# A change to a kernel

A Trainium2 kernel in raw Bass. Each change is traced through the code before it is run; then its result is given, and at the end why.

## The inputs

From the reference program:

~~~python
D_MODEL = 1024
BATCH = 1
SEQ = 256
DEPTH = 1
DEC_BATCH = 8
DEC_SEQ = 4
PAST_LEN = 2048
PAGE_SIZE = 128
MIX_DIM = D_MODEL
RWKV_DIM = MIX_DIM // 2
HEAD_DIM = 64
RWKV_HEADS = RWKV_DIM // HEAD_DIM
CONV_DIM = MIX_DIM - RWKV_DIM
CONV_WIDTH = 31
DECAY_LORA = 64
AAA_LORA = 64
GATE_LORA = 128
VRES_LORA = 32
SHIFT_DIM = 3 * RWKV_DIM + DECAY_LORA + AAA_LORA + GATE_LORA
PROJ_DIM = SHIFT_DIM + 2 * CONV_DIM
N_EXPERTS = 32
TOP_K = 4
D_FF = D_MODEL
SWIGLU_LIMIT = 7.0
SWIGLU_ALPHA = 1.702
EXPERT_BLOCK = 128
LN_EPS = 1e-5
GN_EPS = 64e-5
DEEPNORM_ALPHA = (2 * DEPTH) ** 0.25
DEEPNORM_BETA = (8 * DEPTH) ** -0.25
kernel_name = "rwkv7_conformer_conv_moe_deepnorm_adaln_step"
~~~

The reference program's inputs, by name, type and shape:

~~~text
x_prompt: float32 [1, 256, 1024]
x_sample: float32 [8, 4, 1024]
state_wkv: float32 [1, 8, 8, 64, 64]
state_shift: float32 [1, 8, 1792]
state_conv: float32 [1, 8, 30, 512]
c_prompt: float32 [1, 1024]
c_sample: float32 [8, 1024]
w_in: float32 [1, 1024, 2816]
tm_mu: float32 [1, 1792]
w0: float32 [1, 512]
w2: float32 [1, 64, 512]
a0: float32 [1, 512]
a2: float32 [1, 64, 512]
g2: float32 [1, 128, 512]
v0: float32 [0, 512]
v1: float32 [0, 512, 32]
v2: float32 [0, 32, 512]
k_k: float32 [1, 512]
k_a: float32 [1, 512]
r_k: float32 [1, 8, 64]
lnx_g: float32 [1, 512]
lnx_b: float32 [1, 512]
conv_w: float32 [1, 31, 512]
conv_b: float32 [1, 512]
conv_ln_g: float32 [1, 512]
conv_ln_b: float32 [1, 512]
w_out: float32 [1, 1024, 1024]
ada_w: float32 [1, 1024, 6144]
ada_b: float32 [1, 6144]
ln1_g: float32 [1, 1024]
ln1_b: float32 [1, 1024]
ln2_g: float32 [1, 1024]
ln2_b: float32 [1, 1024]
router_w: float32 [1, 1024, 32]
router_b: float32 [1, 32]
w_gu: float32 [1, 32, 1024, 2048]
b_gu: float32 [1, 32, 2048]
w_dn: float32 [1, 32, 1024, 1024]
b_dn: float32 [1, 32, 1024]
~~~

## The kernel

This version passes the check below. Parts that the changes do not touch are left out, as marked.

~~~python
from contextlib import ExitStack
import concourse.bass as bass
from concourse import mybir
F32 = mybir.dt.float32
I32 = mybir.dt.int32
U32 = mybir.dt.uint32
ALU = mybir.AluOpType
ACT = mybir.ActivationFunctionType
AX = mybir.AxisListType.X
P = 128
D = 1024
KD = D // P
NPR = 256
NB, NT = 8, 4
NS = NB * NT
N = NPR + NS
TILES = [(0, P), (P, P), (NPR, NS)]
H, HD = 8, 64
CH = 4
SH = 14
ZB = 22
EXT = 1 + NPR + NB * (1 + NT)
TAPS = 31
PC = TAPS - 1 + NPR
SC = TAPS - 1 + NT
UW = PC + NB * SC
L = 32
E = 32
FF = D
C = 64
MAXIT = E + (N * 4) // (C + 1)
END_BANKS = [0, 3, 4, 5, 6, 7]
ALPHA = 2.0 ** 0.25
C0 = 0.6065306597126334
WB = 6
NORM_STEPS = [("stats", 0), ("stats", 1), ("factors", 0), ("stats", 2), ("factors", 1), ("out", 0), ("factors", 2),
              ("out", 1), ("out", 2)]
LN_EPS, GN_EPS = 1e-5, 64e-5
LIMIT, SWI = 7.0, 1.702
def columns(*widths):
    at, table = 0, {}
    for name, width in widths:
        table[name] = at
        at += width
    return table, at
PAR, NPAR = columns(("mu", SH), ("w0", CH), ("a0", CH), ("kk", CH), ("ka", CH), ("rk", CH), ("lg", CH), ("lb", CH),
                    ("cw", CH * TAPS), ("cb", CH), ("cg", CH), ("cbt", CH), ("adab", 2 * KD))
CST, NCST = columns(("ident", P), ("tri", 2 * P), ("low", P), ("tri_s", 2 * NS), ("low_s", NS), ("scan", N),
                    ("head", P), ("c512", P), ("sel", P + NS), ("before", P), ("ones", P),
                    ("slot", C), ("bmask", NB), ("item", MAXIT + 1))
def rounds(t):
    return 4 if t < 2 else 1
def psum_units():
    names = ["modT"] + [f"z{b}" for b in range(ZB)]
    names += [f"{x}{b}" for x in "wag" for b in range(CH)] + [f"kk{b}" for b in range(CH)] + ["row0"]
    names += [f"rk{b}" for b in range(CH)] + ["row1"]
    names += [f"{x}tok{t}" for t in range(3) for x in "bkva"]
    for t in range(3):
        names += [f"G{t}_{h}" for h in range(H)] + [f"A{t}_{g}" for g in range(2)]
        for m in range(1, rounds(t) + 1):
            names += [f"N{t}_{m}_{g}" for g in range(2)]
            if m < rounds(t):
                names += [f"NT{t}_{m}_{g}" for g in range(2)]
            names += [f"TT{t}_{m}_{g}" for g in range(2)]
        names += [f"W{t}", f"ZA{t}", f"ZV{t}"]
        if t < 2:
            for q in range(4):
                names += [f"U{t}_{q}_0", f"U{t}_{q}_1", f"Y{t}_{q}_0", f"Y{t}_{q}_1", f"S{t}_{q}"]
        else:
            names += ["UY0", "UY1", "Us"] + [f"Ss{b}" for b in range(CH)]
        names += [f"Y{t}"]
    names += [f"gm{b}" for b in range(CH)] + ["cm"] + [f"gv{b}" for b in range(CH)] + ["cv"]
    for t in range(3):
        names += [f"{x}_{t}_{j}" for x in ("g1", "mix") for j in range(2)]
    for t in range(3):
        names += [f"{x}_{t}_{j}" for x in ("sc2", "sh2") for j in range(2)]
        names += [f"hT{t}_{j}" for j in range(2)] + [f"lg{t}"]
    names += ["rank0", "rank1", "rank2", "count", "gt0", "gt1", "gt2"]
    return {n: (i % 8, i // 8) for i, n in enumerate(names)}
class Counted:
    def __init__(self, eng, step):
        self.eng, self.step, self.n = eng, step, {}
    def __call__(self, ins, sem=None, wait=True):
        sem = self.step if sem is None else sem
        self.n[sem.name] = self.n.get(sem.name, 0) + 1
        ins.then_inc(sem, 1)
        if wait:
            self.eng.wait_ge(sem, self.n[sem.name])
def build(nc, io):
    unit = psum_units()
    with ExitStack() as ctx:
        def sem(name):
            return ctx.enter_context(nc.semaphore(name))
        arena = ctx.enter_context(nc.sbuf_tensor("arena", [P, 53000], F32))
        cumi = ctx.enter_context(nc.sbuf_tensor("cumi", [P, E + 1], I32))
        item_i = ctx.enter_context(nc.sbuf_tensor("item_i", [P, MAXIT + 1], I32))
        top_i = ctx.enter_context(nc.sbuf_tensor("top_i", [P, 3, 8], U32))
        slot_i = ctx.enter_context(nc.sbuf_tensor("slot_i", [P, 12], U32))
        ps = ctx.enter_context(nc.psum_tensor("ps", [P, 8, 512], F32))
        y_dram = nc.dram_tensor("y_slots", (MAXIT * C, D), F32, kind="Internal").ap()
        res_dram = nc.dram_tensor("residual", (3, P, D), F32, kind="Internal").ap()
        gate2_dram = nc.dram_tensor("gate2_rows", (9, 2, 512), F32, kind="Internal").ap()
        def at(off, *shape):
            n = 1
            for s in shape:
                n *= s
            a = arena[:, off:off + n]
            if len(shape) == 2:
                a = a.rearrange("p (a b) -> p a b", a=shape[0])
            if len(shape) == 3:
                a = a.rearrange("p (a b c) -> p a b c", a=shape[0], b=shape[1])
            return a
        W = CH * N
        gu = [at(16384, KD, 2 * FF), at(0, KD, 2 * FF)]
        dn = at(32768, KD, D)
        o = 40960
        par = at(o, NPAR)
        o += NPAR
        cst = at(o, NCST)
        o += NCST
        h2 = at(o, 3, D)
# ... lines 122 to 143 left out
        assert o + 3072 <= 53000
        hT = at(0, KD, N)
        zs = at(2304, SH, EXT)
        zm = at(6462, SH, N)
        ue = at(10560, CH, UW)
        cat = at(12800, KD, N)
        rows = at(15104, 2, 512)
        adab = at(16128, 2, 512)
        aT, gate, kp, EI, bonus, bt, kt = [at(17152 + i * W, CH, N) for i in range(7)]
        usg, lact, YT, ysq, yrs = bonus, kt, kp, bt, kt
        AR = at(25216, CH, 2, N)
# ... lines 155 to 164 left out
        dprev = at(32128, N)
        cs, cT, modT = at(32416, KD, 9), at(32488, KD, 9), at(32560, 16, 9)
        ST, STd = at(16128, CH, HD), at(16384, CH, HD)
        zero = h2[:, 2, 0:512]
        cvp = h2[:, 0:2, :].rearrange("p a b -> p (a b)")[:, 0:W].rearrange("p (c n) -> p c n", c=CH)
        ada_buf = [at(32768 + i * 4096, KD, 512) for i in range(2)]
        win_buf = [at(25216 + i * 1024, KD, P) for i in range(WB)]
        w_out = at(32768, KD, D)
        lora = at(moe0 + 512, 2, 512)
        shift_in = at(moe0, SH, NB)
# ... lines 175 to 178 left out
        oh, mk, lgt, Gd, ohs = at(11264, 12, E), at(11648, 3, E), at(11744, 3, E), at(11840, 3, E), at(moe0 + 2 * FF, 12, E)
        rw, rb, h2T = at(12288, KD, E), at(12544, E), at(moe0, KD, N)
        stats = small[:, 320:356].rearrange("p (t a b) -> p t a b", t=3, a=2)
        mv, rstd, nmr = small[:, 356:362].rearrange("p (t a) -> p t a", t=3), small[:, 362:365], small[:, 365:368]
        top_v, idxf, e4, esum = small[:, 20:28], small[:, 28:36], small[:, 36:40], small[:, 40:41]
        cnt, npf, npt, cumf = small[:, 48:80], small[:, 80:112], small[:, 112:144], small[:, 144:177]
        sidx, slotv = small[:, 180:192], small[:, 192:288]
        yg, fr = at(0, 12, D), at(12288, 3, D)
        fx, fg, fln, bdn, g2r = at(16384, 3, D), at(19456, 3, D), at(22528, 2, D), at(24576, D), at(25600, 2, 512)
        dgate = at(26624, 12, P)
        def c_(name, w, n=P, p0=0):
            return cst[p0:p0 + n, CST[name]:CST[name] + w]
        def p_(name, i):
            return par[:, PAR[name] + i:PAR[name] + i + 1]
        ident = c_("ident", P)
        def smp(a):
            return a.rearrange("p (b t) -> p b t", b=NB)
        filled = [sem(f"bank{b}_filled") for b in range(8)]
        emptied = [sem(f"bank{b}_emptied") for b in range(8)]
        (sum_ready, norm_ready, normed, gate2_ready, gate2_read, dgate_ready, prod_done, router_in, zero_ready, ring_free, var_ready, root_ready, params_in, x_in, rows_in, ada_used, states_in, lora_in, wkv_in, wout_in, tail_in, moe_in, csig_ready, cs_ready,
         h_ready, zm_ready, tanh_ready, gsig_ready, u_ready, sq_ready, rk_ready, cum_ready, exp_ready, tilde_ready,
         st_ready, tt0_ready, zr_ready, um_ready, conv_done, ysq_ready, yc_ready, cvc_ready, cvsq_ready, cvn_ready,
         cvsg_ready, cat_ready, x1_ready, h2_ready, delta_ready, e4_ready, mask_ready, gd_ready, shift_ready,
         table_ready, stored, spilled, vstep, astep) = [sem(n) for n in (
             "sum_ready norm_ready normed gate2_ready gate2_read dgate_ready conv_products router_in zero_ready ring_free var_ready root_ready params_in x_in rows_in ada_used states_in lora_in wkv_in wout_in tail_in moe_in csig_ready cs_ready "
             "h_ready zm_ready tanh_ready gsig_ready u_ready sq_ready rk_ready cum_ready exp_ready tilde_ready "
             "st_ready tt0_ready zr_ready um_ready conv_done ysq_ready yc_ready cvc_ready cvsq_ready cvn_ready "
             "cvsg_ready cat_ready x1_ready h2_ready delta_ready e4_ready mask_ready gd_ready shift_ready "
             "table_ready stored spilled vector_step scalar_step").split()]
        ada_in = [sem(f"ada_in{i}") for i in range(2)]
        win_in = [sem(f"win_in{i}") for i in range(WB)]
        gu_in = [[sem(f"gu{s}_in{c}") for c in range(4)] for s in range(2)]
        dn_in = [sem(f"dn_in{c}") for c in range(2)]
        (slot_ready, pick_ready, sel_ready, gathered, rows_read, tokens_turned, hTe_ready, gu_done, gate_ready, lin_ready, sig_ready, prod_ready, act_ready,
         act_turned, actT_ready, dn_done, y_out, y_stored, final_in, bias_ready, out_ready, fstep) = [
             sem(n) for n in ("slot_ready pick_ready sel_ready gathered rows_read tokens_turned hTe_ready gu_done gate_ready lin_ready sig_ready "
                              "prod_ready act_ready act_turned actT_ready dn_done y_out y_stored final_in bias_ready "
                              "out_ready final_step").split()]
        rowsg_in = [sem(f"rows_gathered{t}") for t in range(3)]
        def evicted(eng, name):
            b, i = unit[name]
            eng.wait_ge(emptied[b], i + 1)
        def arrived(eng, name):
            b, i = unit[name]
            eng.wait_ge(filled[b], i + 1)
            return ps[:, b, :]
        def read(ins, name):
            ins.then_inc(emptied[unit[name][0]], 1)
            return name
        block = ctx.enter_context(nc.Block())
        @block.sync
        def _(sp):
            sp.dma_start(cst, io["cst"]).then_inc(params_in, 16)
            sp.dma_start(par, io["par"]).then_inc(params_in, 16)
            sp.dma_start(cT, io["cT"]).then_inc(params_in, 16)
            sp.dma_start(hT, io["xT"]).then_inc(x_in, 16)
            def load_ada(n):
                if n >= 2:
                    if n - 2 in (3, 7):
                        arrived(sp, {3: "modT", 7: "row0"}[n - 2])
                    else:
                        sp.wait_ge(ada_used, n - 1 - (n > 5) - (n > 9))
                sp.dma_start(ada_buf[n % 2], io["ada"][n]).then_inc(ada_in[n % 2], 16)
            for n in range(4):
                load_ada(n)
            for b in range(ZB):
                if b >= WB:
                    arrived(sp, f"z{b - WB}")
                sp.dma_start(win_buf[b % WB], io["win"][b]).then_inc(win_in[b % WB], 16)
                if b == WB - 1:
                    load_ada(4)
                    load_ada(5)
                    sp.dma_start(lora, io["lora"]).then_inc(lora_in, 16)
                    sp.dma_start(shift_in, io["shiftT"]).then_inc(states_in, 16)
                    sp.dma_start(ue[:, :, 0:TAPS - 1], io["conv0"]).then_inc(states_in, 16)
                    for c in range(CH):
                        sp.dma_start(ue[:, c, PC:UW].rearrange("p (b s) -> p b s", b=NB)[:, :, 0:TAPS - 1],
                                     io["convs"][:, c, :, :]).then_inc(states_in, 16)
            for j in range(4):
                sp.dma_start(adab[32 * j:32 * j + 9, :, :], io["adab_rows"][j]).then_inc(rows_in, 16)
            sp.wait_ge(zero_ready, 1)
            for j in range(2):
                sp.dma_start(y_dram[E * C:MAXIT * C, 512 * j:512 * j + 512].rearrange("(p a) n -> p a n", p=64),
# ... lines 262 to 269 left out
            for n in range(6, 12):
                load_ada(n)
            arrived(sp, "row1")
            sp.dma_start(w_out, io["w_out"]).then_inc(wout_in, 16)
            evicted(sp, "row1")
            for j in range(2):
                sp.dma_start(gate2_dram[:, j, :], rows[32 * (2 + j):32 * (2 + j) + 9, 1, :]).then_inc(spilled, 16)
            evicted(sp, "vtok2")
            sp.dma_start(ST0, io["wkvT"]).then_inc(wkv_in, 16)
            evicted(sp, "S1_3")
            sp.dma_start(io["wkv_p"], ST).then_inc(stored, 16)
# ... lines 281 to 285 left out
            for t, (a, n) in enumerate(TILES):
                sp.dma_start(xin[0:n, t, :], io["x"][a:a + n, :]).then_inc(tail_in, 16)
            for i in range(2):
                sp.dma_start(lnp[:, i, :], io["ln"][i:i + 1, :].to_broadcast([P, D])).then_inc(tail_in, 16)
            sp.dma_start(rw, io["rw"]).then_inc(tail_in, 16)
            sp.dma_start(rb[0:1, :], io["rb"]).then_inc(tail_in, 16)
            wg, wd = io["w_gu"], io["w_dn"]
            def load_gu(s, e, chunks=range(4)):
                for c in chunks:
                    sp.dma_start(gu[s][:, 2 * c:2 * c + 2, :],
                                 wg[bass.ds(e, 1), 256 * c:256 * c + 256, :].rearrange("e (k p) n -> p (e k) n", p=P)
                                 ).then_inc(gu_in[s][c], 16)
            def load_dn(e):
                for c in range(2):
                    sp.dma_start(dn[:, 4 * c:4 * c + 4, :],
                                 wd[bass.ds(e, 1), 512 * c:512 * c + 512, :].rearrange("e (k p) n -> p (e k) n", p=P)
                                 ).then_inc(dn_in[c], 16)
# ... lines 303 to 308 left out
            arrived(sp, "lg2")
            sp.dma_start(b_gu[0:E, :], io["b_gu"]).then_inc(moe_in, 16)
            sp.wait_ge(spilled, 16 * 5)
            load_gu(1, 1, (0, 1, 3))
# ... lines 313 to 334 left out
                sp.dma_start(fln[:, i, :], io["ln"][2 + i:3 + i, :].to_broadcast([P, D])).then_inc(final_in, 16)
            sp.dma_start(bdn[0:E, :], io["b_dn"]).then_inc(final_in, 16)
            for t, (a, n) in enumerate(TILES):
                sp.wait_ge(out_ready, t + 1)
                sp.dma_start(io["y"][a:a + n, :], fr[0:n, t, :]).then_inc(stored, 16)
            sp.wait_ge(stored, 16 * 11)
        @block.gpsimd
        def _(pool):
            taps = par[:, PAR["cw"]:PAR["cw"] + CH * TAPS].rearrange("p (c k) -> p c k", c=CH)
            ptt = nc.gpsimd.tensor_tensor
            y = cat[:, CH:2 * CH, :]
            def windows(k):
                yield (cvp[:, :, 0:NPR], ue[:, :, bass.ds(k, NPR)],
                       taps[:, :, bass.ds(k, 1)].to_broadcast([P, CH, NPR]))
                for c in range(CH):
                    us = ue[:, c, PC:UW].rearrange("p (b s) -> p b s", b=NB)
                    yield (smp(cvp[:, c, NPR:N]), us[:, :, bass.ds(k, NT)],
                           taps[:, c, bass.ds(k, 1)].unsqueeze(2).to_broadcast([P, NB, NT]))
            pool.wait_ge(params_in, 48)
            pool.wait_ge(states_in, 16 * 6)
            pool.wait_ge(u_ready, 2 * CH)
            nc.gpsimd.tensor_copy(y, par[:, PAR["cb"]:PAR["cb"] + CH].unsqueeze(2).to_broadcast([P, CH, N])
                                  ).then_inc(conv_done, 1)
            with pool.Fori(0, TAPS) as k:
                for p, u, w in windows(k):
                    ptt(p, u, w, ALU.mult).then_inc(prod_done, 1)
                pool.wait_ge(prod_done, k * (1 + CH) + 1 + CH)
                pool.wait_ge(conv_done, k + 1)
                ptt(y, y, cvp, ALU.add).then_inc(conv_done, 1)
                pool.wait_ge(conv_done, k + 2)
            pool.wait_ge(table_ready, 5)
            total = pool.value_load(cumi[0:1, E:E + 1], min_val=0, max_val=MAXIT)
            mark = small[:, 314:315]
            nc.gpsimd.memset(mark, 0.0).then_inc(ring_free, 1)
            pool.wait_ge(ring_free, 1)
            pool.wait_ge(dn_done, total)
            nc.gpsimd.tensor_tensor(mark, mark, mark, ALU.add).then_inc(ring_free, 1)
            pool.wait_ge(ring_free, 2)
            pool.wait_ge(y_stored, total * 32 + 32)
            nc.gpsimd.tensor_tensor(mark, mark, mark, ALU.add).then_inc(ring_free, 1)
            pool.wait_ge(ring_free, 3)
            for t, (a, n) in enumerate(TILES):
                for k in range(4):
                    pool.indirect_dma_start(
                        out=yg[0:n, 4 * t + k, :], out_offset=None, in_=y_dram[:, :],
                        in_offset=bass.IndirectOffsetOnAxis(ap=slot_i[0:n, 4 * t + k:4 * t + k + 1], axis=0),
                    ).then_inc(rowsg_in[t], 16)
        @block.tensor
        def _(pe):
            def open_(name):
                b, i = unit[name]
                if i:
                    pe.wait_ge(emptied[b], i)
                return ps[:, b, :]
            def close(ins, name):
                ins.then_inc(filled[unit[name][0]], 1)
            def mm(out, lhsT, rhs, first=True, last=True):
                return nc.tensor.matmul(out, lhsT, rhs, start=first, stop=last)
            def turn(out, src, n=P):
                return nc.tensor.transpose(out, src, ident[0:n, 0:n])
            pe.wait_ge(cs_ready, 1)
            q = open_("modT")
            for n in range(4):
                pe.wait_ge(ada_in[n % 2], 16 * (n // 2 + 1))
                for m in range(4):
                    c9 = (4 * n + m) * 9
                    for k in range(KD):
                        last = mm(q[:, c9:c9 + 9], ada_buf[n % 2][:, k, P * m:P * m + P], cs[:, k, :],
                                  k == 0, k == KD - 1)
                if n == 3:
                    close(last, "modT")
                else:
                    last.then_inc(ada_used, 1)
            def condition_rows(r):
                q = open_(f"row{r}")
                for j in range(4):
                    n = 4 + 4 * r + j
                    pe.wait_ge(ada_in[n % 2], 16 * (n // 2 + 1))
                    for k in range(KD):
                        last = mm(q[32 * j:32 * j + 9, :], cs[:, k, :], ada_buf[n % 2][:, k, :], k == 0, k == KD - 1)
                    if j == 3:
                        close(last, f"row{r}")
                    else:
                        last.then_inc(ada_used, 1)
            pe.wait_ge(h_ready, 1)
            for b in range(ZB):
                q = open_(f"z{b}")
                pe.wait_ge(win_in[b % WB], 16 * (b // WB + 1))
                for k in range(KD):
                    last = mm(q[:, 0:N], win_buf[b % WB][:, k, :], hT[:, k, :], k == 0, k == KD - 1)
                close(last, f"z{b}")
            pe.wait_ge(lora_in, 16)
            pe.wait_ge(tanh_ready, 1)
            for b in range(CH):
# ... lines 429 to 453 left out
            for t, (a, n) in enumerate(TILES):
                mkt = at(MK0, H, 4 * n)
                Nb, NTb, TTb = [[at(nbuf[2 * x + y], 2, CH, n) for y in range(2)] for x in range(3)]
                for h in range(H):
                    g, b = h % 2, h // 2
                    pr = slice(64 * g, 64 * g + 64)
                    q = open_(f"G{t}_{h}")
                    for i, x in enumerate((bt, kt)):
# ... lines 462 to 464 left out
                for g in range(2):
                    pr = slice(64 * g, 64 * g + 64)
                    q = open_(f"A{t}_{g}")
                    for b in range(CH):
# ... lines 469 to 472 left out
                for m in range(1, rounds(t) + 1):
                    for g in range(2):
                        evicted(pe, f"A{t}_{g}" if m == 1 else f"N{t}_{m - 1}_{g}")
                        if m > 1:
                            evicted(pe, f"NT{t}_{m - 1}_{g}")
                        q = open_(f"N{t}_{m}_{g}")
                        for b in range(CH):
                            NTp = mkt[0:n, 2 * b + g, 0:n] if m == 1 else NTb[(m - 1) % 2][0:n, g, b, :]
                            last = mm(q[0:n, n * b:n * b + n], NTp, Nb[(m - 1) % 2][0:n, g, b, :])
                        close(last, f"N{t}_{m}_{g}")
                    for g in range(2):
# ... lines 484 to 486 left out
                        for b in range(CH):
                            NTp = mkt[0:n, 2 * b + g, 0:n] if m == 1 else NTb[(m - 1) % 2][0:n, g, b, :]
                            last = mm(q[0:n, n * b:n * b + n], Nb[(m - 1) % 2][0:n, g, b, :], NTp)
                        close(last, f"NT{t}_{m}_{g}")
                    for g in range(2):
                        evicted(pe, f"N{t}_{m}_{g}")
                        if m == 1:
                            pe.wait_ge(tt0_ready, 2 * t + g + 1)
                        else:
                            evicted(pe, f"TT{t}_{m - 1}_{g}")
                        q = open_(f"TT{t}_{m}_{g}")
# ... lines 498 to 551 left out
                else:
                    pe.wait_ge(wkv_in, 16)
                    pe.wait_ge(zr_ready, 1)
                    for g in range(2):
# ... lines 556 to 603 left out
            def picks(p0, t):
                c0, n = (0, P) if t < 2 else (P, NS)
                return c_("sel", P + NS, 9, p0)[:, c0:c0 + n]
            def spread(name, r, j, t):
                close(mm(open_(name)[0:TILES[t][1], :], picks(32 * j, t), rows[32 * j:32 * j + 9, r, :]), name)
            for r in range(2):
                evicted(pe, f"row{r}")
            pe.wait_ge(wout_in, 16)
            pe.wait_ge(cat_ready, 2 * CH)
            for t, (a, n) in enumerate(TILES):
                for j in range(2):
                    spread(f"g1_{t}_{j}", 0, j, t)
                for j in range(2):
# ... lines 617 to 619 left out
                    close(last, f"mix_{t}_{j}")
            pe.wait_ge(tail_in, 16 * 7)
            for t, (a, n) in enumerate(TILES):
                for j in range(2):
# ... lines 624 to 653 left out
            pe.wait_ge(table_ready, 5)
            pe.wait_ge(moe_in, 16)
            qG, qT, qY, qH = ps[:, 0, :], ps[:, 3, :], ps[:, 4, :], ps[:, 5, :]
            def gather(it):
                pe.wait_ge(pick_ready, it + 1)
                for t, (a, n) in enumerate(TILES):
                    for j in range(2):
                        last = mm(qG[64 * j:64 * j + 64, :], pick[0:n, t, :], h2[0:n, t, 512 * j:512 * j + 512],
                                  t == 0, t == 2)
                last.then_inc(gathered, 1)
            def bias(it):
                pe.wait_ge(gate_ready, it + 1)
                pe.wait_ge(lin_ready, it + 1)
                pe.wait_ge(sel_ready, it + 1)
                for x in range(2):
                    for j in range(2):
                        mm(ps[64 * j:64 * j + 64, 1 + x, :], sel_e[0:E, :],
                           b_gu[0:E, FF * x + 512 * j:FF * x + 512 * j + 512], True, False)
            def turn_tokens(it):
                pe.wait_ge(rows_read, it + 1)
                for b in range(4):
                    last = turn(qH[:, P * b:P * b + P], gS[:, P * b:P * b + P])
                last.then_inc(tokens_turned, 1)
# ... lines 677 to 679 left out
            with pe.Fori(0, E // 2) as pair:
                e = pair * 2
                for s in range(2):
                    first = pe.value_load(cumi[0:1, bass.ds(e + s, 1)], min_val=0, max_val=MAXIT)
                    end = pe.value_load(cumi[0:1, bass.ds(e + (s + 1), 1)], min_val=0, max_val=MAXIT)
                    with pe.Fori(first, end) as it:
                        pe.wait_ge(hTe_ready, it + 1)
                        for k in range(KD):
                            if k % 2 == 0:
                                pe.wait_ge(gu_in[s][k // 2], e * 8 + 16)
                            for x in range(2):
                                for j in range(2):
                                    last = mm(ps[64 * j:64 * j + 64, 1 + x, :],
                                              hTe[:, k % 4, C * (k // 4):C * (k // 4) + C],
                                              gu[s][:, k, FF * x + 512 * j:FF * x + 512 * j + 512], False, k == KD - 1)
                        last.then_inc(gu_done, 1)
                        gather(it + 1)
# ... lines 697 to 703 left out
                        pe.wait_ge(y_out, it + 1)
                        for k in range(KD):
                            if k % 4 == 0:
                                pe.wait_ge(dn_in[k // 4], e * 16 + 16 * (s + 1))
                            for j in range(2):
                                last = mm(qY[64 * j:64 * j + 64, :], actT[:, k % 4, C * (k // 4):C * (k // 4) + C],
                                          dn[:, k, 512 * j:512 * j + 512], k == 0, k == KD - 1)
                        last.then_inc(dn_done, 1)
            total = pe.value_load(cumi[0:1, E:E + 1], min_val=1, max_val=MAXIT)
            pe.wait_ge(y_out, total + 1)
            pe.wait_ge(final_in, 16 * 7)
            for t, (a, n) in enumerate(TILES):
                for j in range(2):
                    mm(ps[0:n, END_BANKS[2 * t + j], :], picks(0, t), g2r[0:9, j, :]).then_inc(gate2_ready, 1)
            for t, (a, n) in enumerate(TILES):
                for j in range(2):
                    pe.wait_ge(gate2_read, 2 * t + j + 1)
                    last = mm(ps[0:n, END_BANKS[2 * t + j], :], gT[0:E, a:a + n], bdn[0:E, 512 * j:512 * j + 512],
                              True, j == 1)
                last.then_inc(bias_ready, 1)
            pe.wait_ge(dgate_ready, 12)
            for t, (a, n) in enumerate(TILES):
                pe.wait_ge(rowsg_in[t], 64)
                for k in range(4):
                    last = mm(ps[0:n, END_BANKS[2 * t], :], dgate[0:n, 4 * t + k, 0:n], yg[0:n, 4 * t + k, 0:512],
                              False, k == 3)
                last.then_inc(sum_ready, 1)
        @block.scalar
        def _(act):
            run = Counted(act, astep)
            f = nc.scalar.activation
            roots = []
            def root(x):
                roots.append(0)
                act.wait_ge(var_ready, len(roots))
                run(f(x, x, ACT.Sqrt), root_ready, wait=False)
            act.wait_ge(params_in, 48)
            run(f(cs, cT, ACT.Sigmoid), csig_ready, wait=False)
            act.wait_ge(x_in, 16)
            for b in range(ZB):
                q = arrived(act, f"z{b}")
                if b < SH:
                    run(nc.scalar.copy(zs[:, b, 1:1 + NPR], q[:, 0:NPR]), wait=False)
                    read(nc.scalar.copy(smp_ext(zs[:, b, 1 + NPR:EXT])[:, :, 1:1 + NT], smp(q[:, NPR:N])), f"z{b}")
                elif b % 2 == 0:
                    read(f(usg[:, (b - SH) // 2, :], q[:, 0:N], ACT.Sigmoid), f"z{b}")
            act.wait_ge(zm_ready, SH)
            run(f(lact[0:64, 0, :], zm[0:64, 12, :], ACT.Tanh), tanh_ready, wait=False)
            run(f(lact[:, 1, :], zm[:, 13, :], ACT.Sigmoid), gsig_ready, wait=False)
            for b in range(CH):
                read(f(sg[:, b, :], arrived(act, f"w{b}")[:, 0:N], ACT.Sigmoid, bias=p_("w0", b)), f"w{b}")
            for b in range(CH):
                read(f(aT[:, b, :], arrived(act, f"a{b}")[:, 0:N], ACT.Sigmoid, bias=p_("a0", b)), f"a{b}")
            for b in range(CH):
                read(nc.scalar.copy(gate[:, b, :], arrived(act, f"g{b}")[:, 0:N]), f"g{b}")
# ... lines 759 to 767 left out
            for t, (a, n) in enumerate(TILES):
# ... lines 769 to 779 left out
                if t < 2:
                    read(nc.scalar.copy(ZAT, q), f"ZA{t}")
                    for c in range(4):
                        for g in range(2):
                            pr = slice(64 * g, 64 * g + 64)
                            u = f"Y{t}_{c}_{g}"
                            read(nc.scalar.copy(YT[pr, :, a + L * c:a + L * c + L],
                                                arrived(act, u)[pr, 0:CH * L].rearrange("p (b n) -> p b n", b=CH)), u)
                else:
                    read(nc.scalar.copy(ZR[:, :, 0, :], q[:, 0:CH * n].rearrange("p (b n) -> p b n", b=CH)), f"ZA{t}")
                    for g in range(2):
                        pr = slice(64 * g, 64 * g + 64)
                        qv = arrived(act, f"UY{g}")[:, 0:2 * CH * NS].rearrange("p (b a n) -> p b a n", b=CH, a=2)
                        run(nc.scalar.copy(Utr[pr, :, :], qv[pr, :, 0, :]), wait=False)
# ... lines 794 to 805 left out
            def normalise(x, t, n):
                normed_n.append(0)
                act.wait_ge(norm_ready, len(normed_n))
                run(f(x, x, ACT.Identity, scale=rstd[0:n, t:t + 1], bias=nmr[0:n, t:t + 1]), normed, wait=False)
            act.wait_ge(tail_in, 16 * 7)
            for t, (a, n) in enumerate(TILES):
                for j in range(2):
# ... lines 813 to 820 left out
            for t, (a, n) in enumerate(TILES):
                for j in range(2):
                    u = f"hT{t}_{j}"
                    read(nc.scalar.copy(h2T[:, 4 * j:4 * j + 4, a:a + n],
                                        arrived(act, u)[:, 0:4 * n].rearrange("p (b n) -> p b n", b=4)), u)
# ... lines 826 to 849 left out
            for t, (a, n) in enumerate(TILES):
                for j in range(2):
                    act.wait_ge(gate2_ready, 2 * t + j + 1)
                    nc.scalar.copy(fg[0:n, t, 512 * j:512 * j + 512], ps[0:n, END_BANKS[2 * t + j], :]
                                   ).then_inc(gate2_read, 1)
            for kind, t in NORM_STEPS:
                a, n = TILES[t]
# ... lines 857 to 861 left out
        def _(dve):
            run = Counted(dve, vstep)
            V = nc.vector
            tt, ts, stt = V.tensor_tensor, V.tensor_scalar, V.scalar_tensor_tensor
            def free(ins, name):
                read(ins, name)
                evicted(dve, name)
            def ask_root(count):
                count(V.memset(small[:, 313:314], 0.0), var_ready, wait=False)
                roots.append(0)
                return len(roots)
            def invert_root(x, count=run):
                n = ask_root(count)
                dve.wait_ge(root_ready, n)
                count(V.reciprocal(x, x))
            roots = []
            run(V.memset(zs[:, :, 0:1], 0.0))
            run(V.memset(gslot, -1.0))
            dve.wait_ge(params_in, 48)
            dve.wait_ge(csig_ready, 1)
            run(tt(cs, cs, cT, ALU.mult), cs_ready)
            run(ts(omk, par[:, PAR["ka"]:PAR["ka"] + CH], -1.0, 1.0, ALU.mult, ALU.add))
            ab = par[:, PAR["adab"]:PAR["adab"] + 16].unsqueeze(2).to_broadcast([P, 16, 9])
            free(tt(modT, arrived(dve, "modT")[:, 0:144].rearrange("p (a b) -> p a b", a=16), ab, ALU.add), "modT")
            run(ts(modT[:, 8:16, :], modT[:, 8:16, :], 1.0, None, ALU.add))
            dve.wait_ge(x_in, 16)
            for k in range(KD):
                run(ts(hT[:, k, 0:NPR], hT[:, k, 0:NPR], modT[:, 8 + k, 0:1], modT[:, k, 0:1], ALU.mult, ALU.add),
                    wait=False)
            for k in range(KD):
                hs = smp(hT[:, k, NPR:N])
                run(tt(hs, hs, modT[:, 8 + k, 1:9].unsqueeze(2).to_broadcast([P, NB, NT]), ALU.mult))
                run(tt(hs, hs, modT[:, k, 1:9].unsqueeze(2).to_broadcast([P, NB, NT]), ALU.add),
                    h_ready if k == KD - 1 else None)
            run(V.memset(zero, 0.0), zero_ready, wait=False)
            def condition_rows(r):
                if r == 0:
                    dve.wait_ge(rows_in, 64)
                q = arrived(dve, f"row{r}")
                for j in range(4):
                    s = slice(32 * j, 32 * j + 9)
                    ins = tt(rows[s, r, :], q[s, :], adab[s, r, :], ALU.add)
                    if j == 3:
                        free(ins, f"row{r}")
                    else:
                        run(ins, wait=False)
            dve.wait_ge(states_in, 16 * 6)
            zse = [smp_ext(zs[:, b, 1 + NPR:EXT]) for b in range(SH)]
            for b in range(SH):
# ... lines 911 to 933 left out
            for b in range(CH):
                u = f"kk{b}"
                free(ts(kkn[:, b, :], arrived(dve, u)[:, 0:N], 1e-24 / HD, None, ALU.max), u)
            invert_root(kkn)
            run(stt(kkn, kkn, 0.125, t1, ALU.mult, ALU.mult))
# ... lines 939 to 948 left out
            for b in range(CH):
                u = f"rk{b}"
                free(stt(bonus[:, b, :], arrived(dve, u)[:, 0:N], float(HD), v_[:, b, :], ALU.mult, ALU.mult), u)
            condition_rows(0)
            run(tt(t1, kkn, aT, ALU.mult))
# ... lines 954 to 972 left out
            for t, (a, n) in enumerate(TILES):
                for i, x in enumerate("bkva"):
                    if i % 2:
                        free(V.tensor_copy(tok[x][0:n, t, :], arrived(dve, f"{x}tok{t}")[0:n, :]), f"{x}tok{t}")
            for t, (a, n) in enumerate(TILES):
                mkt = at(MK0, H, 4 * n)
                tri = c_("tri", 2 * n, n) if t < 2 else c_("tri_s", 2 * n, n)
                low = c_("low", n, n) if t < 2 else c_("low_s", n, n)
                N0 = at(nbuf[0], 2, CH, n)
                TTb = [at(nbuf[4 + y], 2, CH, n) for y in range(2)]
                for h in range(H):
                    u = f"G{t}_{h}"
                    free(tt(mkt[0:n, h, :].rearrange("p (a b) -> p a b", a=2),
                            arrived(dve, u)[0:n, 0:4 * n].rearrange("p (a b) -> p a b", a=2),
                            tri.unsqueeze(1).to_broadcast([n, 2, 2 * n]), ALU.mult), u)
# ... lines 988 to 1054 left out
            for b in range(CH):
                run(ts(cv[:, b, :], cv[:, b, :], p_("cg", b), p_("cbt", b), ALU.mult, ALU.add), cvn_ready)
            dve.wait_ge(root_ready, y_root)
            run(V.reciprocal(yrs, yrs))
            run(tt(YT, YT, yrs, ALU.mult))
# ... lines 1060 to 1066 left out
            def norm_step(kind, t, x, g, b, step, ready):
# ... lines 1068 to 1075 left out
                elif kind == "factors":
                    dve.wait_ge(root_ready, asked[t])
                    step(V.reciprocal(r1, r1))
                    step(stt(m1, mv[0:n, t, 0:1], -1.0, r1, ALU.mult, ALU.mult), norm_ready, wait=False)
                else:
                    scaled.append(0)
                    dve.wait_ge(normed, len(scaled))
                    step(tt(x, x, g[0:n, :], ALU.mult))
                    step(tt(x, x, b[0:n, :], ALU.add), ready)
            def mixed(t):
                n = TILES[t][1]
                for j in range(2):
                    js = slice(512 * j, 512 * j + 512)
                    evicted(dve, f"g1_{t}_{j}")
                    u = f"mix_{t}_{j}"
                    free(tt(tA[0:n, t, js], tA[0:n, t, js], arrived(dve, u)[0:n, :], ALU.mult), u)
                run(stt(xa[0:n, t, :], xin[0:n, t, :], ALPHA, tA[0:n, t, :], ALU.mult, ALU.add))
            def modulated(t):
                n = TILES[t][1]
                for j in range(2):
                    js = slice(512 * j, 512 * j + 512)
                    u = f"sc2_{t}_{j}"
                    free(stt(h2[0:n, t, js], arrived(dve, u)[0:n, :], 1.0, xa[0:n, t, js], ALU.add, ALU.mult), u)
                for j in range(2):
                    js = slice(512 * j, 512 * j + 512)
                    u = f"sh2_{t}_{j}"
                    free(tt(h2[0:n, t, js], h2[0:n, t, js], arrived(dve, u)[0:n, :], ALU.add), u)
            dve.wait_ge(tail_in, 16 * 7)
            for kind, t in NORM_STEPS:
                if kind == "stats":
# ... lines 1106 to 1155 left out
            def choose(it):
                e = dve.value_load(item_i[0:1, bass.ds(it, 1)], min_val=0, max_val=E - 1)
                ts(slot, slot, float(C), None, ALU.add).then_inc(slot_ready, 1)
                dve.wait_ge(slot_ready, it + 1)
                tt(pick, gslot[:, :, bass.ds(e, 1)].to_broadcast([P, 3, C]),
                   slot.unsqueeze(1).to_broadcast([P, 3, C]), ALU.is_equal).then_inc(pick_ready, 1)
                V.tensor_copy(sel_e[0:E, :], cst[0:E, bass.ds(e + CST["ident"], 1)].to_broadcast([E, C])
                              ).then_inc(sel_ready, 1)
# ... lines 1164 to 1180 left out
            for t, (a, n) in enumerate(TILES):
                for k in range(4):
                    ts(dgate[0:n, 4 * t + k, 0:n], ident[0:n, 0:n], gates[0:n, t, k:k + 1], None, ALU.mult
                       ).then_inc(dgate_ready, 1)
            dve.wait_ge(final_in, 16 * 7)
            for kind, t in NORM_STEPS:
                n = TILES[t][1]
                if kind == "stats":
# ... lines 1189 to 1194 left out
                    fin(tt(right, right, fg[0:n, t, 512:D], ALU.mult))
                    dve.wait_ge(sum_ready, t + 1)
                    fin(tt(left, ps[0:n, END_BANKS[2 * t], :], fg[0:n, t, 0:512], ALU.mult))
                    fin(stt(fr[0:n, t, :], fx[0:n, t, :], ALPHA, fr[0:n, t, :], ALU.mult, ALU.add))
                norm_step(kind, t, fr[0:n, t, :], fln[:, 0, :], fln[:, 1, :], fin, out_ready)
def smp_ext(a):
    return a.rearrange("p (b t) -> p b t", b=NB)
def kernel(**inputs):
# ... lines 1203 to 1207 left out
    def blocks(v):
        v = v.reshape(v.shape[:-1] + (-1, P))
        return np.moveaxis(v, (-1, -2), (0, 1))
    cst = np.zeros((P, NCST), f)
    def put(name, a):
        cst[0:a.shape[0], CST[name]:CST[name] + a.shape[1]] = a
    i = np.arange(P)
    same = (i[:, None] // L) == (i[None, :] // L)
# ... lines 1216 to 1225 left out
    put("scan", np.tile(reset, (P, 1)))
# ... lines 1227 to 1236 left out
    put("slot", np.tile(np.arange(C, dtype=f) - C, (P, 1)))
    put("item", np.tile(np.arange(MAXIT + 1, dtype=f), (P, 1)))
    put("bmask", ((j[:, None] // NT) == np.arange(NB)[None, :]).astype(f))
    par = np.concatenate([blocks(x["tm_mu"][0]), blocks(x["w0"][0]), blocks(x["a0"][0]), blocks(x["k_k"][0]),
                          blocks(x["k_a"][0]), blocks(x["r_k"][0].reshape(-1)), blocks(x["lnx_g"][0]),
                          blocks(x["lnx_b"][0]), blocks(x["conv_w"][0]).reshape(P, -1), blocks(x["conv_b"][0]),
                          blocks(x["conv_ln_g"][0]), blocks(x["conv_ln_b"][0]), blocks(x["ada_b"][0][0:2 * D])], 1)
    tokens = np.concatenate([x["x_prompt"].reshape(NPR, D), x["x_sample"].reshape(NS, D)])
    cond = np.concatenate([x["c_prompt"], x["c_sample"]])
    def cols(w, width):
        return w.reshape(KD, P, -1, width).transpose(2, 1, 0, 3)
# ... lines 1248 to 1250 left out
    arrays = {
        "cst": cst, "par": par, "cT": blocks(cond), "xT": blocks(tokens), "x": tokens,
        "adab_rows": np.stack([np.tile(ada_b[[4 + g, 8 + g]][None], (9, 1, 1)) for g in range(4)]),
# ... lines 1254 to 1268 left out
    io = {k[3:]: nc.dram_tensor(k, v.shape, mybir.dt.from_np(v.dtype), kind="ExternalInput").ap()
          for k, v in arrays.items()}
    for k, shape in outs.items():
        io[k] = nc.dram_tensor(f"out_{k}", shape, F32, kind="ExternalOutput").ap()
# ... lines 1273 to 1285 left out
~~~

## The check

Each version is built for the chip and then run in the instruction-level simulator with its race detector on. The run must end, and the outputs must be finite and agree with the reference within bounds. A version can fail by a data race, a semaphore race, a deadlock, NaN or inf, wrong values, a read of memory that it has not written, or a refusal by the build. The simulator fills memory that was never written with NaN and refuses most reads of bytes that still belong to an earlier tile.

## Change 1, to the kernel above

~~~diff
--- before.py
+++ after.py
@@ -51,7 +51,7 @@
 def rounds(t):
     return 4 if t < 2 else 1
 def psum_units():
-    names = ["modT"] + [f"z{b}" for b in range(ZB)]
+    names = ["first", "modT"] + [f"z{b}" for b in range(ZB)]
     names += [f"{x}{b}" for x in "wag" for b in range(CH)] + [f"kk{b}" for b in range(CH)] + ["row0"]
     names += [f"rk{b}" for b in range(CH)] + ["row1"]
     names += [f"{x}tok{t}" for t in range(3) for x in "bkva"]
@@ -195,12 +195,12 @@
             return a.rearrange("p (b t) -> p b t", b=NB)
         filled = [sem(f"bank{b}_filled") for b in range(8)]
         emptied = [sem(f"bank{b}_emptied") for b in range(8)]
-        (sum_ready, norm_ready, normed, gate2_ready, gate2_read, dgate_ready, prod_done, router_in, zero_ready, ring_free, var_ready, root_ready, params_in, x_in, rows_in, ada_used, states_in, lora_in, wkv_in, wout_in, tail_in, moe_in, csig_ready, cs_ready,
+        (cond_in, sum_ready, norm_ready, normed, gate2_ready, gate2_read, dgate_ready, prod_done, router_in, zero_ready, ring_free, var_ready, root_ready, params_in, x_in, rows_in, ada_used, states_in, lora_in, wkv_in, wout_in, tail_in, moe_in, csig_ready, cs_ready,
          h_ready, zm_ready, tanh_ready, gsig_ready, u_ready, sq_ready, rk_ready, cum_ready, exp_ready, tilde_ready,
          st_ready, tt0_ready, zr_ready, um_ready, conv_done, ysq_ready, yc_ready, cvc_ready, cvsq_ready, cvn_ready,
          cvsg_ready, cat_ready, x1_ready, h2_ready, delta_ready, e4_ready, mask_ready, gd_ready, shift_ready,
          table_ready, stored, spilled, vstep, astep) = [sem(n) for n in (
-             "sum_ready norm_ready normed gate2_ready gate2_read dgate_ready conv_products router_in zero_ready ring_free var_ready root_ready params_in x_in rows_in ada_used states_in lora_in wkv_in wout_in tail_in moe_in csig_ready cs_ready "
+             "cond_in sum_ready norm_ready normed gate2_ready gate2_read dgate_ready conv_products router_in zero_ready ring_free var_ready root_ready params_in x_in rows_in ada_used states_in lora_in wkv_in wout_in tail_in moe_in csig_ready cs_ready "
              "h_ready zm_ready tanh_ready gsig_ready u_ready sq_ready rk_ready cum_ready exp_ready tilde_ready "
              "st_ready tt0_ready zr_ready um_ready conv_done ysq_ready yc_ready cvc_ready cvsq_ready cvn_ready "
              "cvsg_ready cat_ready x1_ready h2_ready delta_ready e4_ready mask_ready gd_ready shift_ready "
@@ -228,18 +228,20 @@
         block = ctx.enter_context(nc.Block())
         @block.sync
         def _(sp):
-            sp.dma_start(cst, io["cst"]).then_inc(params_in, 16)
-            sp.dma_start(par, io["par"]).then_inc(params_in, 16)
-            sp.dma_start(cT, io["cT"]).then_inc(params_in, 16)
-            sp.dma_start(hT, io["xT"]).then_inc(x_in, 16)
+            sp.dma_start(cT, io["cT"]).then_inc(cond_in, 16)
             def load_ada(n):
                 if n >= 2:
                     if n - 2 in (3, 7):
-                        arrived(sp, {3: "modT", 7: "row0"}[n - 2])
+                        arrived(sp, {3: "first", 7: "row0"}[n - 2])
                     else:
                         sp.wait_ge(ada_used, n - 1 - (n > 5) - (n > 9))
                 sp.dma_start(ada_buf[n % 2], io["ada"][n]).then_inc(ada_in[n % 2], 16)
-            for n in range(4):
+            for n in range(2):
+                load_ada(n)
+            sp.dma_start(cst, io["cst"]).then_inc(params_in, 16)
+            sp.dma_start(par, io["par"]).then_inc(params_in, 16)
+            sp.dma_start(hT, io["xT"]).then_inc(x_in, 16)
+            for n in range(2, 4):
                 load_ada(n)
             for b in range(ZB):
                 if b >= WB:
@@ -350,7 +352,7 @@
                     us = ue[:, c, PC:UW].rearrange("p (b s) -> p b s", b=NB)
                     yield (smp(cvp[:, c, NPR:N]), us[:, :, bass.ds(k, NT)],
                            taps[:, c, bass.ds(k, 1)].unsqueeze(2).to_broadcast([P, NB, NT]))
-            pool.wait_ge(params_in, 48)
+            pool.wait_ge(params_in, 32)
             pool.wait_ge(states_in, 16 * 6)
             pool.wait_ge(u_ready, 2 * CH)
             nc.gpsimd.tensor_copy(y, par[:, PAR["cb"]:PAR["cb"] + CH].unsqueeze(2).to_broadcast([P, CH, N])
@@ -393,18 +395,24 @@
             def turn(out, src, n=P):
                 return nc.tensor.transpose(out, src, ident[0:n, 0:n])
             pe.wait_ge(cs_ready, 1)
-            q = open_("modT")
+            q = open_("first")
             for n in range(4):
                 pe.wait_ge(ada_in[n % 2], 16 * (n // 2 + 1))
-                for m in range(4):
-                    c9 = (4 * n + m) * 9
-                    for k in range(KD):
-                        last = mm(q[:, c9:c9 + 9], ada_buf[n % 2][:, k, P * m:P * m + P], cs[:, k, :],
-                                  k == 0, k == KD - 1)
+                for k in range(KD):
+                    for j in range(4):
+                        last = mm(q[32 * j:32 * j + 9, P * n:P * n + P], cs[:, k, :],
+                                  ada_buf[n % 2][:, k, P * j:P * j + P], k == 0, k == KD - 1)
                 if n == 3:
-                    close(last, "modT")
+                    close(last, "first")
                 else:
                     last.then_inc(ada_used, 1)
+            pe.wait_ge(params_in, 32)
+            evicted(pe, "first")
+            q = open_("modT")
+            for m in range(16):
+                s = slice(32 * (m % 4), 32 * (m % 4) + 9)
+                last = nc.tensor.transpose(q[:, 9 * m:9 * m + 9], rows[s, 0, P * (m // 4):P * (m // 4) + P], ident[s, s])
+            close(last, "modT")
             def condition_rows(r):
                 q = open_(f"row{r}")
                 for j in range(4):
@@ -737,7 +745,7 @@
                 roots.append(0)
                 act.wait_ge(var_ready, len(roots))
                 run(f(x, x, ACT.Sqrt), root_ready, wait=False)
-            act.wait_ge(params_in, 48)
+            act.wait_ge(cond_in, 16)
             run(f(cs, cT, ACT.Sigmoid), csig_ready, wait=False)
             act.wait_ge(x_in, 16)
             for b in range(ZB):
@@ -877,10 +885,18 @@
             roots = []
             run(V.memset(zs[:, :, 0:1], 0.0))
             run(V.memset(gslot, -1.0))
-            dve.wait_ge(params_in, 48)
+            dve.wait_ge(cond_in, 16)
             dve.wait_ge(csig_ready, 1)
             run(tt(cs, cs, cT, ALU.mult), cs_ready)
+            dve.wait_ge(params_in, 32)
             run(ts(omk, par[:, PAR["ka"]:PAR["ka"] + CH], -1.0, 1.0, ALU.mult, ALU.add))
+            q = arrived(dve, "first")
+            for j in range(4):
+                ins = V.tensor_copy(rows[32 * j:32 * j + 9, 0, :], q[32 * j:32 * j + 9, :])
+                if j == 3:
+                    free(ins, "first")
+                else:
+                    run(ins, wait=False)
             ab = par[:, PAR["adab"]:PAR["adab"] + 16].unsqueeze(2).to_broadcast([P, 16, 9])
             free(tt(modT, arrived(dve, "modT")[:, 0:144].rearrange("p (a b) -> p a b", a=16), ab, ALU.add), "modT")
             run(ts(modT[:, 8:16, :], modT[:, 8:16, :], 1.0, None, ALU.add))
~~~

### Trace

1. Hunks in order.
- `psum_units` gains "first" at index 0, so every later unit moves up one index.
- `cond_in` is a new semaphore, in both the name tuple and the string.
- Sync: `cT` goes first on `cond_in`, then ada 0 and 1, `cst` and `par` on `params_in` (32 in all), `hT`, then ada 2 and 3. The n = 5 load waits on "first" instead of "modT".
- Pool: the wait on `params_in` drops to 32.
- PE: the modT product becomes [9,128] rows in unit "first". Sixteen transposes of `rows[s, 0, ...]` then go into unit "modT".
- ACT: the first wait becomes `cond_in` 16.
- DVE: `cond_in` 16, later `params_in` 32, then four copies from "first" into `rows`.

2. Does the index shift alter which units share a bank? Units share a bank when their indices differ by a multiple of 8, and a shift by one keeps every old pair. "first" is (0,0), "modT" (1,0), z0 (2,0), z6 (0,1), z7 (1,1). Opening z6 waits `emptied[0]` ≥ 1, which `free(ins, "first")` supplies. Opening z7 waits `emptied[1]` ≥ 1, which the modT add supplies. The dynamic part is sound.

3. Does the shift meet the fixed banks of the expert stage? Counting names: 2+22 = 24, +12+4+1+4+1 = 46 and +12 = 58. The two long tiles add 56 each, giving 170, and the short one 25, giving 195. Then +10 = 205, +12 = 217, +21 = 238 and +7 = 245. So gt0, gt1 and gt2 have indices 242 to 244, in banks 2, 3 and 4 (formerly 1, 2 and 3), and count is in bank 1. PE waits `table_ready` 5 before bank 0 and its neighbours are reused. The readers of the gt units are in left-out lines of kernel, so this stays open without being a finding.

4. Can sync block itself? `cT` is issued before any wait. ada 0 and 1 have no wait, and `cst`, `par` and `hT` are issued before `load_ada(2)`. That load waits `ada_used` ≥ 1, from PE's n = 0, which needs only `cs_ready` and ada 0. For n = 3 the wait is 2. For n = 4 it is 3, met after PE's n = 2. For n = 5, `arrived(sp, "first")` waits `filled[0]` ≥ 1, given by the last matmul that reads buffer 1 for n = 3. For n = 6 the wait is 6-1-1 = 4: three increments from the first phase and one from row0's j = 0, which read n = 4 out of buffer 0. No load is early, and no cycle appears.

5. Semaphore counts: `params_in` receives 16+16 = 32, and Pool, PE and DVE wait for 32, the full count. `cond_in` receives 16 and its waits are for 16. The semaphores total roughly 118, below the 256 on the core, of which some are reserved. ACT reads `p_("w0", b)` only after z units arrive. Those follow `h_ready`, which DVE raises after its own `params_in` wait, so the parameters are ordered for ACT too.

6. Are the new row products correct? lhsT `cs[:, k, :]` is [128,9] and rhs is [128,128], so the output is [9,128] at partitions 32j. For n = 0, k = 0, j = 0..3, each `start` clears one quadrant's bits. k = 1..7 accumulate there, since the four open groups lie in four different quadrants. At n = 1 the clear touches bits only, and the n = 0 groups are complete, so their data stay. n = 3 fills columns 384..511, exactly the end of the bank. Zero regions per bank × quadrant, as the Trainium skill's PSUM page has them, permit the interleave. All of these use full 128-row contraction and different column tiles.

7. Copies from "first": partitions 32j..32j+8 go to the same partitions of `rows`, fp32 PSUM to SBUF, legal for VectorE. The j = 3 copy raises `emptied[0]` and the earlier three precede it in VectorE's strict FIFO. PE's `evicted(pe, "first")` waits for 1. `rows` spans 15104..16127, between `cat`'s end at 15104 and `adab` at 16128. `condition_rows(0)` rewrites row 0 of it only after DVE has waited for modT, hence after the transposes' reads.

8. Is the transposed layout right? m = 0 reads partitions 0..8, columns 0..127. m = 5 reads partitions 32..40, columns 128..255, which hold n = 1, j = 1, block 5. m = 15 reads partitions 96..104, columns 384..511. Outputs land at 9m..9m+8, as the add expects. `ident[s, s]` is a 9×9 identity at the same partitions as the input, so it is legal and its values are right.

9. May these sixteen transposes write one bank? Each contracts 9 partitions starting at 0, 32, 64 and 96 in turn, so m = 0, 1, 2 and 3 sit in four different row tiles. Each writes `q[:, 9 * m:9 * m + 9]`: all 128 partitions, hence all quadrants, of bank 1. The loop has no wait; only m = 15 raises a semaphore. The TensorE page of the Trainium skill says matmuls in different row groups run concurrently, with starts about 4 ns apart. PE's program order therefore does not keep their writes apart.

10. Do disjoint columns save it? The PSUM page of the Trainium skill says two TensorE writes from different row tiles of one tiling mode into one bank × quadrant collide, with an error at four or more fp32 columns per matmul. Here each has nine columns. m = 0 in row tile 0 and m = 1 in row tile 32 both touch bank 1, quadrants 0 to 3. Nothing printed orders them, so the access is a PSUM bank conflict.

11. Is there a printed counterexample where such writes coexist? `spread` uses partitions 32j, but g1_t_0 and g1_t_1 are separate units in neighbouring banks. The A, N and UY units are split by g, and each half has its own bank. `bias` and `gather` start at partition 0, whose rows overlap the full-height tile. The old modT product used all 128 rows. So the new loop is the first printed place with different row tiles in one bank.

12. Weighing: the DMA order, counts, layout and accumulation bits all hold. The hidden readers of gt units remain a small unknown. The transpose loop is met early, before any z unit, and on every schedule has neighbouring row tiles writing one bank without a wait. The forecast is a bank conflict reported as a race; the remaining doubt is whether the detector treats two writes of the same engine in this way.

Verdict before the run: it fails with a data race (chance of passing: 32 in 100).

### Result

The version failed with a data race.

~~~text
PsumBankConflict: PSUM bank conflict (core 0): PE WRITE(ps) and the earlier PE WRITE(ps) both use PSUM bank 1, partitions 0-31, and nothing orders them: the earlier instruction is PE instruction #129 and engine PE is only synchronized with PE instructions through #128. PSUM collision: two Tensor Engine matmuls from different row tiles (stationary operands at SBUF partitions 0 and 32, tiling mode 32x128) write the same PSUM bank quadrant (partitions 0-127 and 0-127) without ordering. The PE array runs different row tiles of one tiling mode concurrently; on trn2 this is NRT error 1004 (PSUM_COLLISION) at 4 or more fp32 columns per matmul and silently wrong sums at 1-2 columns.
Prior Instruction I-625 :  PE Matmult wait:S[bank0_emptied]>=1 out=[dt.float32@ps_set+512:[[4096, 128], [1, 9]]] in=[dt.float32@arena_set+41154:[[53000, 9], [1, 9]], dt.float32@arena_set+15104:[[53000, 9], [1, 128]]] start_tensor_calc=True stop_tensor_calc=True is_transpose=True tile_size=(32, 128) tile_position=(0, 0) 
Current Instruction I-626 :  PE Matmult out=[dt.float32@ps_set+521:[[4096, 128], [1, 9]]] in=[dt.float32@arena_set+1737186:[[53000, 9], [1, 9]], dt.float32@arena_set+1711104:[[53000, 9], [1, 128]]] start_tensor_calc=True stop_tensor_calc=True is_transpose=True tile_size=(32, 128) tile_position=(32, 0) 
~~~

## Trying a fix

Steps 9 and 10 found it: PE #129 and its successor, I-625 and I-626, are m = 0 and m = 1, row tiles 0 and 32, both in bank 1. The repair can finish one row tile's transposes before the next starts; no other printed loop shows this slip.

~~~diff
--- before.py
+++ after.py
@@ -196,4 +196,5 @@
         filled = [sem(f"bank{b}_filled") for b in range(8)]
         emptied = [sem(f"bank{b}_emptied") for b in range(8)]
+        cond_turned = sem("cond_turned")
         (cond_in, sum_ready, norm_ready, normed, gate2_ready, gate2_read, dgate_ready, prod_done, router_in, zero_ready, ring_free, var_ready, root_ready, params_in, x_in, rows_in, ada_used, states_in, lora_in, wkv_in, wout_in, tail_in, moe_in, csig_ready, cs_ready,
          h_ready, zm_ready, tanh_ready, gsig_ready, u_ready, sq_ready, rk_ready, cum_ready, exp_ready, tilde_ready,
@@ -410,7 +411,12 @@
             evicted(pe, "first")
             q = open_("modT")
-            for m in range(16):
-                s = slice(32 * (m % 4), 32 * (m % 4) + 9)
-                last = nc.tensor.transpose(q[:, 9 * m:9 * m + 9], rows[s, 0, P * (m // 4):P * (m // 4) + P], ident[s, s])
+            for j in range(4):
+                s = slice(32 * j, 32 * j + 9)
+                for n in range(4):
+                    m = 4 * n + j
+                    last = nc.tensor.transpose(q[:, 9 * m:9 * m + 9], rows[s, 0, P * n:P * n + P], ident[s, s])
+                if j < 3:
+                    last.then_inc(cond_turned, 1)
+                    pe.wait_ge(cond_turned, j + 1)
             close(last, "modT")
             def condition_rows(r):
~~~

Four transposes of one row tile now run together, and the last one's completion is awaited before the next row tile starts: waits for 1, 2 and 3, each already supplied by PE itself, so no cycle arises. The same sixteen blocks reach the same columns, and the last closes "modT". The remaining risk is the shifted bank of gt2, 4 instead of 3, against left-out waits of the expert stage. That weighs less than the closed conflict. Chance of passing: 80 in 100.

The patched version passed the check.

The pass confirms that three waits of PE on its own completions order the four row tiles, and that the unit shift of change 1, gt2's move to bank 4 included, holds in the simulator; the patched version was not run on a chip. The patch cures the fault. Only the overlap between row tiles is given up; rows in "first", the early `cT` and the transposes stay. The forecast's risk rested on left-out waits.

## Why change 1 failed

The deciding rule is in the message and on the PSUM page that step 10 names: different row tiles of one tiling mode may not write one bank and quadrant unordered, and disjoint columns do not help. Before the change the modT product contracted all 128 rows, so it had no second row tile. A chip would be harmed: at nine fp32 columns that page reports `PSUM_COLLISION`, error 1004. This kernel was not run on one.

The trace in hindsight. The forecast of the trace was right: step 9 found the row tiles and the missing wait, and step 10 ruled out disjoint columns as a defence. The unit counts (58, 170, 195, 245) and the roughly 118 semaphores hold.

The result settles step 12's doubt: the checker does treat these two PE writes, whose row tiles differ, as a bank conflict. The readers of the gt units in step 3 rested on left-out lines, and the failing run stopped before them. The patched version leaves the unit table of change 1 as it was and passed, so that placement is now run as well. No second fault showed.

To carry over. When a change makes TensorE read operands at start partitions 0, 32, 64 and 96 in small-contraction matmuls or transposes, list the bank and quadrants each writes. Different row tiles of one tiling mode need separate banks or quadrants, or a wait or an explicit drain, even when their columns are disjoint.
